# A change to a kernel

A Trainium2 kernel in raw Bass. Each change is traced through the code before it is run; then its result is given, and at the end why.

## The inputs

From the reference program:

~~~python
D_MODEL = 1024
BATCH = 1
SEQ = 128
DEPTH = 2
DEC_BATCH = 1
DEC_SEQ = 512
PAST_LEN = 128
GRID_W = 64
N_BRANCH = 4
BRANCH_W = 256
CONV_W = 3
GQA_HEADS = 4
GQA_KV_HEADS = 2
GQA_GROUP = GQA_HEADS // GQA_KV_HEADS
GQA_HEAD_DIM = 64
RET_HEADS = 4
RET_KEY_DIM = 64
RET_VAL_DIM = 64
RET_CHUNK = 128
DIFF_HEADS = 4
DIFF_HEAD_DIM = 32
Q_BLOCK = 128
ROPE_THETA = 10000.0
EPS = 1e-6
GQA_Q_W = GQA_HEADS * GQA_HEAD_DIM
GQA_KV_W = GQA_KV_HEADS * GQA_HEAD_DIM
RET_QK_W = RET_HEADS * RET_KEY_DIM
RET_V_W = RET_HEADS * RET_VAL_DIM
DIFF_QK_W = DIFF_HEADS * 2 * DIFF_HEAD_DIM
DIFF_V_W = DIFF_HEADS * 2 * DIFF_HEAD_DIM
IN_WIDTHS = (
    BRANCH_W, BRANCH_W, BRANCH_W, BRANCH_W,
    GQA_Q_W, GQA_KV_W, GQA_KV_W, BRANCH_W,
    RET_QK_W, RET_QK_W, RET_V_W, BRANCH_W,
    DIFF_QK_W, DIFF_QK_W, DIFF_V_W, BRANCH_W,
)
IN_W = sum(IN_WIDTHS)
kernel_name = "hybrid_prefix_diffusion_step"
~~~

The reference program's inputs, by name, type and shape:

~~~text
x_prompt: float32 [1, 128, 1024]
x_sample: float32 [1, 512, 1024]
cache_gqa_k: float32 [1, 2, 128, 2, 64]
cache_gqa_v: float32 [1, 2, 128, 2, 64]
cache_diff_k: float32 [1, 2, 128, 4, 2, 32]
cache_diff_v: float32 [1, 2, 128, 4, 64]
state_ret: float32 [1, 2, 2, 4, 64, 64]
c: float32 [1, 1024]
c_ctx: float32 [1024]
w_ada: float32 [2, 1024, 3072]
b_ada: float32 [2, 3072]
norm_gain: float32 [2, 1024]
w_in: float32 [2, 1024, 3840]
conv_w: float32 [2, 3, 256]
gqa_q_gain: float32 [2, 64]
gqa_k_gain: float32 [2, 64]
ret_decay: float32 [2, 2, 4]
diff_lambda: float32 [2, 4, 32]
diff_norm_gain: float32 [2, 64]
w_branch: float32 [2, 4, 256, 1024]
w_mgate: float32 [2, 1024, 4096]
w_out: float32 [2, 1024, 1024]
final_gain: float32 [1024]
~~~

## The kernel

This version passes the check below. Parts that the changes do not touch are left out, as marked.

~~~python
import math
from contextlib import ExitStack
import concourse.bass as bass
import concourse.mybir as mybir
from concourse.alu_op_type import AluOpType as ALU
ACT = mybir.ActivationFunctionType
AX = mybir.AxisListType
F32 = mybir.dt.float32
F32R = mybir.dt.float32r
P = 128
DM = 1024
KT = DM // P
DEPTH = 2
NT = 5
TOK = NT * P
HALF = TOK // 2
GRID_W = 64
RAW = 2
EARLY = 6
EARLY_SLOTS = [2, 3, 4, 5, 1]
CW = 256
WK = KT + 2
EPS = 1e-6
KEYS = 5 * P
CTX_KEYS = 5
O_SCALE = 2.0 ** -30
LAMBDA_INIT = [0.8 - 0.6 * math.exp(-0.3 * l) for l in range(DEPTH)]
A_BG, A_CG, A_IN, A_GATE = 0, 256, 512, 768
B_Q, B_KV, B_GATE = 1024, 1280, 1536
C_Q, C_K, C_V, C_GATE = 1792, 2048, 2304, 2560
D_Q, D_K, D_V, D_GATE = 2816, 3072, 3328, 3584
R_GAIN, R_BADA, R_CONV, R_CTX, R_C, R_END = 0, 16, 64, 76, 84, 92
C_ID, C_ONE, C_RF, C_GF, C_RB, C_GB, C_POS, C_HALF, C_END = 0, 128, 256, 384, 512, 640, 768, 772, 780
ROPE_B, ROPE_D = 4 * 2 * 64, 4 * 2 * 32
class Step:
    def __init__(self, kind, l=0, br="", t=0, h=0, n=0, kt=0, what="", part=0, comps=(), src="", col=0, branch=None,
                 c=0, blk=0, half=0, j=0, pi=0, dest="", b=0, k=0, q=0, of=None):
        self.of = of
        self.kind, self.l, self.br, self.t, self.h, self.n, self.kt = kind, l, br, t, h, n, kt
        self.what, self.part, self.comps, self.src, self.col, self.branch = what, part, comps, src, col, branch
        self.c, self.blk, self.half, self.j, self.pi, self.dest, self.b, self.k, self.q = c, blk, half, j, pi, dest, b, k, q
def spread(main, side):
    out, at = [], 0
    for i, m in enumerate(main):
        out += m
        upto = (i + 1) * len(side) // len(main)
        for s in side[at:upto]:
            out += s
        at = upto
    return out
def staged(rows):
    n = max(g for g, _, _ in rows) + 1
    out = [[] for _ in range(n)]
    for g, _, steps in sorted(rows, key=lambda r: (r[0], r[1])):
        out[g] += steps
    return out
def key_groups(l, br):
    rows = []
    for i, kt in enumerate([0, CTX_KEYS, 1, 2, 3, 4]):
        rows.append((i, 5, [Step("cat", l=l, br=br, what="k", kt=kt)]))
        rows.append((i + 1, 0, [Step("turn", l=l, br=br, what="k", kt=kt)]))
    return staged(rows)
def query_groups(l, br):
    rows = []
    g = 0
    parts = 2 if br == "D" else 1
    for t in range(NT):
        for h in range(4):
            if br == "D" and h % 2 == 0:
                rows.append((g, 6, [Step("cat", l=l, br=br, what="q", t=t, part=h // 2)]))
                rows.append((g + 1, 0, [Step("turn", l=l, br=br, what="q", t=t, part=h // 2)]))
            if br == "B" and h == 0:
                rows.append((g, 6, [Step("cat", l=l, br=br, what="q", t=t, part=0)]))
                rows.append((g + 1, 0, [Step("turn", l=l, br=br, what="q", t=t, part=0)]))
            if br == "D" and t > 0:
                rows.append((g + 2, 9, [Step("map", l=l, br=br, t=t, h=h, comps=[0])]))
                rows.append((g + 3, 9, [Step("map", l=l, br=br, t=t, h=h, comps=[1])]))
                e = g + 3
                g += 2
            else:
                rows.append((g + 2, 9, [Step("map", l=l, br=br, t=t, h=h, comps=list(range(parts)))]))
                e = g + 2
                g += 1
            rows.append((e + 1, 10, [Step("comb", l=l, br=br, t=t, h=h)]))
            e += 2 if br == "B" or t == 0 else 3
            rows.append((e, 2, [Step("pt", l=l, br=br, t=t, h=h)]))
            if h % 2:
                rows.append((e + 1, 1, [Step("pv", l=l, br=br, t=t, h=h)]))
            if h == 3 and br == "D":
                rows.append((e + 2, 3, [Step("oturn", l=l, br=br, t=t)]))
                rows.append((e + 3, 11, [Step("onorm", l=l, br=br, t=t, part=0)]))
                rows.append((e + 5, 11, [Step("onorm", l=l, br=br, t=t, part=1)]))
                rows.append((e + 7, 3, [Step("yturn", l=l, br=br, t=t)]))
    return staged(rows)
# ... lines 95 to 112 left out
def make_plan():
    plan = []
    n_chunk = [0]
    def chunk(l, src, col, branch=None):
        c = Step("load", l=l, n=n_chunk[0], src=src, col=col, branch=branch)
        n_chunk[0] += 1
        return c
    def pieces(c):
        return [Step("split", l=c.l, n=c.n, part=i, of=c) for i in range(4 if c.branch is None else 5)]
    order = [0, 4, 1, 5, 2, 6, 3, 7]
    early = [Step("asplit", l=0, c=c, q=1) for c in order]
    later = [(l, g, kh) for l, g in ((0, 4), (0, 5), (1, 0), (1, 1), (1, 2), (1, 3), (1, 4), (1, 5)) for kh in range(2)]
    for l in range(DEPTH):
        phases = []
        def ysplits(br):
            return [Step("ysplit", l=l, br=br, half=h) for h in range(2)]
        def tok(src, col, dest):
            c = chunk(l, src, col)
            return c, [[Step("ztok", l=l, n=c.n, t=t, dest=dest)] for t in range(NT)]
        def feat(col, dest):
            c = chunk(l, "w_in", col)
            return c, [[Step("zfeat", l=l, n=c.n, blk=b, half=h, dest=dest)] for b in range(2) for h in range(2)]
        def gates(i, pi, q):
            c = chunk(l, "w_mgate", i * DM + q * CW, branch=i)
            return c, [[Step("gate", l=l, n=c.n, blk=b, half=h),
                        Step("branch", l=l, n=c.n, blk=b, half=h, j=2 * q + b, pi=pi)]
                       for b in range(2) for h in range(2)]
        p1 = [tok("w_in", D_K, "dk"), tok("w_in", D_Q, "dq")]
        pa = [feat(A_CG, "cg"), feat(A_IN, "in")]
        p2 = [tok("w_in", D_V, "dv"), feat(D_GATE, "gate"), feat(A_GATE, "agate"), feat(A_BG, "bg")]
        p3 = [gates(0, 0, q) for q in range(4)]
        p4 = [tok("w_in", B_KV, "bkv"), tok("w_in", B_Q, "bq"), feat(B_GATE, "gate")]
        p5 = [gates(3, 1, q) for q in range(4)]
        p6 = [tok("w_in", C_K, "ck"), tok("w_in", C_Q, "cq"), tok("w_in", C_V, "cv"), feat(C_GATE, "gate")]
        p7 = [gates(1, 2, q) for q in range(4)]
        p8 = [gates(2, 3, q) for q in range(4)]
        p9 = []
        for q in range(4):
            c = chunk(l, "w_out", q * CW)
            p9.append((c, [[Step("out", l=l, n=c.n, t=t, q=q)] for t in range(NT)]))
        def units(ch):
            out = []
            for c, us in ch:
                for k, u in enumerate(us):
                    out += [[("chunk", c, 2, 1)] * (k == 0) + [Step("pass", l=l, n=c.n, q=0, of=u[0])], [Step("pass", l=l, n=c.n, q=1, of=u[0])], u]
            return out
        def pair(two):
            (ck, _), (cq, _) = two
            k, q = units(two[:1]), units(two[1:])
            k[0][0], q[0] = ("chunk", ck, 1, 1), q[0][1:]
            q[9] = [("chunk", cq, 1, 1)] + q[9]
            kt, qt = ([sum(x[3 * t:3 * t + 3], []) for t in range(NT)] for x in (k, q))
            out = [kt[0]]
            for t in range(NT - 1):
                out += [kt[t + 1], qt[t]]
            return out + [qt[NT - 1]]
        body = []
        u = units(p1)
        flat = lambda groups: [s for g in groups for s in g]
        if l == 0:
            def quarter(j):
                return [Step("adat", l=0, c=order[2 * j + 1]), Step("scales", l=0, part=j), Step("hquarter", l=0, part=j)]
            for i, c in enumerate(order):
# ... lines 176 to 182 left out
                if i == 7:
                    first = pieces(p1[0][0])
                    for piece in first:
                        piece.k = 1
                    body += first + [Step("lowpart", of=first[p]) for p in (0, 1)]
                body += [Step("hearly", l=0, t=1)] * (i == 4)
                body += [Step("ada", l=0, c=c, of=early[i])]
            body += [Step("xfirst", l=0, t=t) for t in (2, 3, 4)] + [*quarter(3), Step("lowpart", of=first[2]), Step("lowpart", of=first[3]), Step("hturn", l=0, t=1), Step("hstat", l=0, t=2), Step("xscale", l=0, t=2)]
        pr = pair(p1[:2])
        for i, unit in enumerate(pr):
            body += unit
            if l == 0 and i in (1, 3, 5):
                t = 2 + i // 2
                body += [Step("hturn", l=l, t=t)] + [Step("hstat", l=l, t=t + 1), Step("xscale", l=l, t=t + 1)] * (t + 1 < NT)
            if l > 0 and i in (2, 4):
                t = 2 + i // 2
                body += [Step("xscale", l=l, t=t + 1)] * (t + 1 < NT) + [Step("hturn", l=l, t=t)]
        body += [Step("decays")] * (l == 0)
        u = units(pa)
        for t in range(1, NT):
            u[2 * t - 1] = u[2 * t - 1] + [Step("vec", l=l, br="D", t=t, part=1)]
        if l == 0:
            for i in range(4 * DEPTH):
                u[8 + 2 * i] = u[8 + 2 * i] + [Step("mask", l=i // 4, h=i % 4)]
        body += flat(u[:3]) + spread(u[3:], key_groups(l, "D"))
        m = units(p2) + units(p3)
        bg = 15 + 2 * 12
        for i in range(6):
            m[1 + 2 * i] = m[1 + 2 * i] + [Step("conv", l=l, b=i // 3, part=i % 3)]
        for b in range(2):
            m[bg + 2 + 2 * b] = m[bg + 2 + 2 * b] + [Step("conv", l=l, b=b, part=3)]
        m[bg + 11] = m[bg + 11] + [Step("convend", l=l, b=b, half=h) for h in range(2) for b in range(2)] + ysplits("A")
        body += spread(m, query_groups(l, "D"))
        pr = pair(p4[:2])
        pr[0] = pr[0][:2] + ysplits("D") + pr[0][2:]
        for i, unit in enumerate(pr):
            body += unit
            t = i // 2 - 1 if i % 2 == 0 else NT - 1
            if i >= 2 and (i % 2 == 0 or i == 2 * NT - 1):
                body += [Step("vec", l=l, br="B", t=t - 1, part=1)] * (i == 2 * NT - 1)
                body += [Step("vec", l=l, br="B", t=t, part=0)]
            elif i >= 3:
                body += [Step("vec", l=l, br="B", t=i // 2 - 1, part=1)]
        m = units(p4[2:]) + units(p5)
        m[1] = m[1] + [Step("vec", l=l, br="B", t=NT - 1, part=1)]
        body += flat(m[:9]) + spread(m[9:], key_groups(l, "B") + query_groups(l, "B"))
        u = units(p6)
        u[0] = u[0] + ysplits("B")
        body += flat(u[:45])
        body += spread(u[45:] + units(p7), retention_groups(l))
        u = units(p8)
        u[0] = ysplits("C") + [Step("gate_out", l=l)] + u[0]
        for t in range(NT):
            u[2 + 7 * t] = u[2 + 7 * t] + [Step("xload", l=l, t=t)]
        for c in range(2):
            u[36 + 4 * c] = u[36 + 4 * c] + [Step("gate_in", l=l, c=c)]
        for t in range(2):
            u[45 + t] = u[45 + t] + [Step("msplit", l=l, t=t)]
        body += flat(u) + [Step("msplit", l=l, t=2)]
        u = units(p9)
        outs = [u[3 * i + 2][0] for i in range(4 * NT)]
        for i, s in enumerate(outs):
            at = 3 * (i + (s.q < 3)) + 2
            u[at] = u[at] + [Step("square", l=l, t=s.t, q=s.q, of=s)]
        for t in (3, 4):
            u[3 * (t - 3) + 2] = u[3 * (t - 3) + 2] + [Step("msplit", l=l, t=t)]
        body += flat(u[:45])
        for t in range(NT):
            turned = l + 1 < DEPTH and t >= 2
            body += [Step("xscale", l=l + 1, t=0)] * (turned and t == 2)
            body += flat(u[45 + 3 * t:48 + 3 * t])
            body += [Step("xscale", l=l + 1, t=t - 1), Step("hturn", l=l + 1, t=t - 2)] * turned
            if l + 1 < DEPTH:
                body += [Step("scales", l=l + 1)] * (t == 0) + [Step("hstat", l=l + 1, t=t)]
                body += [Step("xout", l=l, t=t)]
            else:
                body += [Step("ynorm", l=l, t=t - 1, part=0)] * (t > 0)
                body += [Step("ynorm", l=l, t=t - 1, part=1)] * (0 < t < NT - 1) + [Step("ystat", l=l, t=t)]
                body += [Step("ynorm", l=l, t=i, part=p) for i, p in ((t - 1, 1), (t, 0), (t, 1))] * (t == NT - 1)
        plan += body
    chunks = [e[1] for e in plan if isinstance(e, tuple)]
    nxt = {c.n: d for c, d in zip(chunks, chunks[1:])}
    out, due, passes = [], [], 0
    for e in plan:
        if isinstance(e, tuple):
            _, c, delay, gap = e
            if later and (c.branch in (1, 2) or (c.src == "w_in" and C_Q <= c.col < D_Q)):
                l, a, kh = later.pop(0)
                load = Step("asplit", l=l, c=a, half=kh)
                due.append((passes + delay + 1, load))
                due += [(passes + delay + 3 + i, Step("adav", l=l, c=a, half=kh, part=i, of=load)) for i in range(4)]
                due += [(passes + delay + (8 + i if len(later) != 4 else 17 + 2 * i), Step("adas", l=l, c=a, half=i)) for i in range(2 * kh)]
            if c.n in nxt:
                due.append((passes + delay, nxt[c.n]))
                for i, piece in enumerate(pieces(nxt[c.n])):
                    piece.k = 1
                    due += [(passes + delay + gap * i, piece), (passes + delay + gap * i + 1 * (delay > 1), Step("lowpart", of=piece))]
            continue
        out.append(e)
        if e.kind == "pass":
            passes += 1
            out += [s for at, s in due if at == passes]
            due = [(at, s) for at, s in due if at > passes]
    assert not later and not due
    return number(out)
def number(plan):
    n = dict.fromkeys(("big", "big_act", "out", "bk", "tg", "tp", "hturn", "to", "sc", "maps", "exps", "rscore",
                       "adat", "adav", "adas", "pieces", "raw", "pow", "es", "head", "comb", "cat", "hstat", "ysplit", "msplit", "mod",
                       "qturn", "kdecay", "qdecay", "ada", "asplit", "vec", "bkd"), 0)
    raw_total = [0] * EARLY
    chunk_used, first_piece = {}, {}
    pieces_of, es_turn, head_to, qslot_sc, last_big = {}, {}, {}, {}, {}
    raws, comb_of, v_tiles = {}, {}, {}
    for s in plan:
        k = s.kind
        s.before = dict(n)
        if k in ("load", "asplit"):
            s.slot = EARLY_SLOTS[n["asplit"] % 5] if s.q == 1 else n["raw"] % RAW
            s.last = raws.get(s.slot)
            raws[s.slot] = s
            raw_total[s.slot] += 32 if k == "load" and s.branch is not None else 16
            s.raw_target = raw_total[s.slot]
            n["raw"] += s.q != 1
            if k == "asplit":
                s.a = n["asplit"]
                n["asplit"] += 1
        if k == "split":
            s.rows = (2 * s.part, 2 * s.part + 2)
            s.used = chunk_used.get(s.n - 2)
            n["pieces"] += 1
            s.of.last_piece = s.piece = n["pieces"]
            if s.part == 0:
                first_piece[s.n] = n["pieces"] - 1
            pieces_of[s.n] = n["pieces"]
        if k == "adav":
            n["adav"] += 2
            s.of.last_use = n["adav"]
        if k == "adas":
            n["adas"] += 1
            s.sc_exp, s.sc_sm = n["exps"], n["rscore"]
        if k == "ada":
            s.a = n["ada"]
            n["ada"] += 1
            assert s.of.a == s.a
        if k in ("ztok", "zfeat", "gate", "out"):
            s.big = n["big"]
            s.bank = s.big % 2
            s.pieces = pieces_of[s.n]
            s.piece0 = first_piece[s.n] if s.n not in chunk_used else None
            s.bank_free = last_big.get(s.bank)
            n["big"] += 1
            chunk_used[s.n] = (n["big"], chunk_used.get(s.n, (0, 0))[1])
            if k == "out":
                n["out"] += 1
                last_big[s.bank] = ("out", n["out"])
            else:
                n["big_act"] += 1
                if k == "ztok" and s.dest in ("dv", "bkv"):
                    v_tiles[(s.l, "D" if s.dest == "dv" else "B", s.t)] = n["big_act"]
                last_big[s.bank] = ("act", n["big_act"])
        if k in ("branch", "ada"):
            s.bk_evac, s.bk_tg = n["bkd"], n["mod"]
            if k == "branch":
                s.bk = n["bk"]
                n["bk"] += 1
                chunk_used[s.n] = (chunk_used[s.n][0], n["bk"])
            if k == "branch" and s.pi == 0:
                n["mod"] = n["tg"]
            else:
                n["bkd"] += 1
        if k == "gate" or (k == "zfeat" and s.dest in ("gate", "agate")):
            s.tg = n["tg"]
            n["tg"] += 1
        if k == "branch":
            s.tg = n["tg"] - 1
            if s.pi == 0:
                n["mod"] = n["tg"]
        if k in ("turn", "pt", "hturn", "rturn") and not (k == "turn" and s.br == "B" and s.what == "q"):
            s.tp = n["tp"]
            s.tp_h = n["hturn"]
            n["tp"] += 1
        if k == "hturn":
            n["hturn"] += 1
        if k in ("pv", "oturn", "yturn", "delta", "rout", "adat") or (k == "turn" and s.br == "B" and s.what == "q"):
            s.to = n["to"]
            n["to"] += 1
        if k in ("map", "rscore"):
            s.sc = n["sc"]
            s.sc_exp, s.sc_sm = n["exps"], n["rscore"]
            n["sc"] += 1
            if k == "map":
                s.map = n["maps"]
                n["maps"] += 1
                s.exp = n["exps"]
                n["exps"] += len(s.comps)
                s.es = n["es"]
                n["es"] += len(s.comps)
                assert all(s.es + c < 4 or s.es + c - 4 in es_turn for c in range(len(s.comps)))
                s.e_free = [es_turn.get(s.es + c - 4, 0) for c in range(len(s.comps))]
            else:
                n["rscore"] += 1
        if k in ("comb", "pt", "pv"):
            mine = [m for m in plan if m.kind == "map" and (m.l, m.br, m.t, m.h) == (s.l, s.br, s.t, s.h)]
            s.es = mine[0].es
            s.exps = mine[-1].exp + len(mine[-1].comps)
        if k == "comb":
            n["comb"] += 1
            comb_of[(s.l, s.br, s.t, s.h)] = n["comb"]
        if k == "pt":
            s.head = n["head"]
# ... lines 393 to 418 left out
        if k in ("hstat", "onorm", "ystat", "vec"):
            if k in ("hstat", "ystat") or (k in ("onorm", "vec") and s.part == 0):
                n["pow"] += 1
            s.pow = n["pow"]
# ... lines 423 to 453 left out
def build(nc, t_in, t_out, x_mid, gate_rows):
    plan = make_plan()
    ctx = ExitStack()
    with ctx:
        def sb(name, shape, dt=F32):
            return ctx.enter_context(nc.sbuf_tensor(name, shape, dt))
        def bank(name, cols=512):
            return ctx.enter_context(nc.psum_tensor(name, [P, cols], F32))
        def sem(name):
            return ctx.enter_context(nc.semaphore(name))
        h_hi = sb("h_hi", [P, KT, TOK], F32R)
        h_lo = sb("h_lo", [P, KT, TOK], F32R)
        w_raw = sb("w_raw", [P, RAW, WK, CW])
        w_hi = sb("w_hi", [P, 2, WK, CW], F32R)
        w_lo = sb("w_lo", [P, 2, WK, CW], F32R)
        merged = sb("merged", [P, KT, TOK])
        za = sb("za", [P, NT, 512])
# ... lines 471 to 473 left out
        ada_sum = nc.alloc_sbuf_tensor_at("ada_sum", [P, 2, 512], F32, offset=k_at + 4 * 6 * P * 4)
        early_raw = nc.alloc_sbuf_tensor_at("early_raw", [P, 3, KT, CW], F32, offset=k_at)
        q_stack = sb("q_stack", [P, 2, 4, P], F32R)
        work = sb("work", [P, 4 * TOK + 2 * TOK + 1024])
# ... lines 478 to 482 left out
        rb = sb("rb", [P, 512])
        ada_rows = sb("ada_rows", [P, CW])
        o_s = sb("o_s", [P, 2, 256])
        cst = sb("cst", [P, 256])
# ... lines 487 to 512 left out
        E, PT, CAT = 0, 4 * TOK, 6 * TOK
# ... lines 514 to 521 left out
        def raw_slot(i):
            return w_raw[:, i, 0:KT, :] if i < RAW else early_raw[:, i - RAW, :, :] if i < 5 else mflat[:, 0:KT * CW].rearrange("p (k n) -> p k n", k=KT)
        def ada_half(s):
            return raw_slot(s.slot).rearrange("p (a b) n -> p a (b n)", b=2)
        def raw_rows(s):
            a, b = s.rows
            return raw_slot(s.of.slot)[:, a:b, :] if b <= KT else w_raw[:, s.of.slot, a:b, :]
        hf = [mflat[:, 2 * DM:3 * DM], mflat[:, 3 * DM:4 * DM]]
        squares = mflat[:, 4 * DM:5 * DM]
# ... lines 531 to 543 left out
        G = [bank("G0"), bank("G1")]
        BK = bank("BK")
        S = bank("S", 1024)
        TP = bank("TP", 1024)
        TO = bank("TO")
# ... lines 549 to 556 left out
        state_in, gain_in = sem("state_in"), sem("gain_in")
        hi_done, lo_done = sem("hi_done"), sem("lo_done")
        big_done, big_evac, out_evac = sem("big_done"), sem("big_evac"), sem("out_evac")
        bk_done, bk_evac, tg_used = sem("bk_done"), sem("bk_evac"), sem("tg_used")
# ... lines 561 to 583 left out
        for s in plan:
            if s.kind == "vec" and s.part == 1 and (s.br, s.t) != ("D", 0):
                vec_index[(s.l, s.br, s.t)] = len(vec_index) + 1
        on_index, yt_index = {}, {}
        for s in plan:
            if s.kind == "onorm" and s.part == 1:
                on_index[(s.l, s.br, s.t)] = len(on_index) + 1
            if s.kind == "yturn":
                yt_index[(s.l, s.br, s.t)] = len(yt_index) + 1
        def raw_chunk(s):
            w = t_in["w_ada" if s.kind == "asplit" else s.src][s.l]
            col = s.c * CW if s.kind == "asplit" else s.col
            return w[:, col:col + CW].rearrange("(k p) c -> p k c", p=P)
        block = ctx.enter_context(nc.Block())
        @block.sync
        def _(sp):
# ... lines 600 to 606 left out
            for s in plan:
                if s.kind in ("load", "asplit"):
                    if s.last and s.last.kind == "load":
                        sp.wait_ge(lo_done, s.last.last_piece)
                    elif s.last and s.last.q == 1:
                        sp.wait_ge(ada_used, s.last.a + 1)
# ... lines 613 to 618 left out
                    sp.dma_start(raw_slot(s.slot), raw_chunk(s)).then_inc(raw_in[s.slot], 16)
                    if s.kind == "load" and s.branch is not None:
                        q = (s.col % DM)
                        sp.dma_start(w_raw[:, s.slot, KT:WK, :],
                                     t_in["w_branch"][s.l, s.branch][:, q:q + CW].rearrange("(k p) c -> p k c", p=P)
                                     ).then_inc(raw_in[s.slot], 16)
                    if s.kind == "load" and s.n == 1:
                        sp.dma_start(shape_c, t_in["consts"][:, C_RF:C_HALF]).then_inc(consts_in, 16)
                        sp.dma_start(lg[:, :, :, :].rearrange("p l a h -> p (l a h)"),
# ... lines 628 to 640 left out
        def _(pool):
# ... lines 642 to 644 left out
            for s in plan:
# ... lines 646 to 689 left out
                if s.kind == "gate_out":
                    pool.wait_ge(to_evac, s.before["to"])
                    pool.wait_ge(as_evac, s.before["adas"])
                    pool.wait_ge(tp_evac, s.before["tp"])
                    pool.wait_ge(cache_out, 16 * 6 * (s.l + 1))
# ... lines 695 to 718 left out
            pool.wait_ge(cache_out, 16 * 6 * DEPTH)
        def kv_view(br, what, src):
            if br == "D":
                c = catb.rearrange("p (m a b d) -> p m a b d", m=8, a=2, b=2)
                if what == "k":
                    x = src.rearrange("p (m d) -> p m d", m=8).unsqueeze(2).broadcast_to([P, 8, 2, 32])
                    return x, c[:, :, 0, :, :], c[:, :, 1, :, :]
                c = catb[:, 0:512].rearrange("p (m a b d) -> p m a b d", m=4, a=2, b=2)
                x = src.rearrange("p (m d) -> p m d", m=4).unsqueeze(2).broadcast_to([P, 4, 2, 32])
                return x, c[:, :, :, 0, :], c[:, :, :, 1, :]
            if what == "k":
                c = catb[:, 0:512].rearrange("p (g w r d) -> p g w r d", g=2, w=2, r=2)
                x = src[:, 0:P].rearrange("p (g d) -> p g d", g=2).unsqueeze(2).broadcast_to([P, 2, 2, 64])
                return x, c[:, :, 0, :, :], c[:, :, 1, :, :]
            c = catb[:, 0:512].rearrange("p (h w d) -> p h w d", h=4, w=2)
            return src.rearrange("p (h d) -> p h d", h=4), c[:, :, 0, :], c[:, :, 1, :]
        def cat_source(s):
            if s.what == "k":
                return kc[:, :] if s.kt == 0 else za[:, 0 if s.kt == CTX_KEYS else s.kt, 256:512]
            return za[:, s.t, 128 * s.part:128 * s.part + 128] if s.br == "D" else za[:, s.t, 0:256]
        def cat_tile(s):
            return s.t if s.what == "q" else 0 if s.kt == CTX_KEYS else s.kt
        def e_slot(i):
            return work[:, E + (i % 4) * TOK:E + (i % 4 + 1) * TOK]
        def p_slot(i):
            return work[:, PT + (i % 2) * TOK:PT + (i % 2 + 1) * TOK]
        def y_source(br):
            return merged[:, 2:4, :] if br == "A" else gy[:, :, :]
        A_SLOT = {"bg": 0, "cg": 2, "in": 4, "agate": 6}
        @block.scalar
        def _(act):
            steps = [0]
            def after(ins):
                steps[0] += 1
                ins.then_inc(act_step, 1)
                act.wait_ge(act_step, steps[0])
            act.wait_ge(cols_ready, 1)
            nc.scalar.activation(tanh_c, cols[:, R_CTX:R_END], ACT.Tanh, scale=0.5).then_inc(tanh_done, 1)
            for s in plan:
# ... lines 758 to 776 left out
                if k == "split":
                    act.wait_ge(raw_in[s.of.slot], s.of.raw_target)
                    if s.n >= 2:
                        for done, count in zip((big_done, bk_done), s.used):
# ... lines 781 to 790 left out
                elif k == "square":
                    act.wait_ge(x_added, s.of.before["out"] + 1)
                    act.wait_ge(yl_done, s.before["ysplit"])
                    act.wait_ge(sq_done, NT + s.of.before["out"])
                    nc.scalar.activation(gflat[:, 0:CW], x_res[s.t][:, s.q * CW:(s.q + 1) * CW], ACT.Square,
                                         accum_out=qsum[:, s.t, s.q:s.q + 1]).then_inc(sq_done, 1)
# ... lines 797 to 830 left out
                elif k in ("ztok", "zfeat", "gate"):
# ... lines 832 to 848 left out
                    if k == "ztok":
# ... lines 850 to 853 left out
                        else:
                            dst = {"dk": za[:, t, 256:512], "dq": za[:, t, 0:256], "dv": zv[:, t, :], "bq": za[:, t, 0:256],
                                   "ck": za[:, t, 256:512], "cq": za[:, t, 0:256], "cv": zv[:, t, :]}[s.dest]
                            scale = {"dq": 32 ** -0.5, "ck": 64 ** -0.5}.get(s.dest, 1.0)
                            nc.scalar.activation(dst, g[:, 0:CW], ACT.Copy, scale=scale).then_inc(big_evac, 1)
                    elif k == "zfeat":
                        half = slice(s.half * HALF, (s.half + 1) * HALF)
# ... lines 861 to 895 left out
                elif k == "map":
# ... lines 897 to 900 left out
                    for i, c in enumerate(s.comps):
# ... lines 902 to 909 left out
                        nc.scalar.activation(dst, src, ACT.Exp, bias=neg_max[:, col:col + 1],
                                             accum_out=e_sum[:, col:col + 1]).then_inc(exp_done, 1)
                elif k == "pt":
                    n = P if s.t == 0 else TOK
# ... lines 914 to 935 left out
        def _(dve):
            steps = [0]
            def after(*ins):
                for i in ins:
                    i.then_inc(dve_step, 1)
                steps[0] += len(ins)
                dve.wait_ge(dve_step, steps[0])
            V = nc.vector
            def ask_rstd(s, src, m, width, scratch, eps=EPS):
                after(V.tensor_tensor(scratch, src, src, ALU.mult))
                dve.wait_ge(pow_done, s.pow - 1)
                after(V.tensor_reduce(msq[:, 0:m], scratch, AX.X, ALU.add))
                V.tensor_scalar(st[:, 0:m], msq[:, 0:m], 1.0 / width, eps, ALU.mult, ALU.add).then_inc(pow_ask, 1)
# ... lines 949 to 959 left out
            for s in plan:
# ... lines 961 to 984 left out
                if k == "lowpart":
                    s = s.of
                    a, b = s.rows
                    dve.wait_ge(hi_done, s.piece)
                    V.tensor_tensor(w_lo[:, s.n % 2, a:b, :], raw_rows(s), w_hi[:, s.n % 2, a:b, :].bitcast(F32), ALU.subtract).then_inc(lo_done, 1)
                if k == "ada":
                    dve.wait_ge(ada_used, s.a + 1)
                    dve.wait_ge(to_done, s.before["to"])
                    V.tensor_copy(ada_rows[:, :], BK[:, 0:CW]).then_inc(bk_evac, 1)
                elif k == "adat":
                    dve.wait_ge(to_done, s.to + 1)
# ... lines 996 to 998 left out
                    V.tensor_tensor(m, m, cols[:, b0:b0 + 2].unsqueeze(2).broadcast_to([P, 2, 2]), ALU.add).then_inc(to_evac, 1)
                elif k == "adav":
                    dve.wait_ge(raw_in[s.of.slot], s.of.raw_target)
                    if s.half == 0 and s.part == 0:
                        dve.wait_ge(as_done, s.before["adas"])
                        dve.wait_ge(sc_done, s.before["sc"])
                    elif s.before["adav"]:
                        dve.wait_ge(ada_added, s.before["adav"])
                    row = ada_half(s.of)[:, s.part, :]
                    for c in range(2):
                        w = cond[:, 4 * s.half + s.part, c:c + 1]
                        if s.half == 0 and s.part == 0:
                            V.tensor_scalar(ada_sum[:, c, :], row, w, None, ALU.mult).then_inc(ada_added, 1)
                        else:
                            V.scalar_tensor_tensor(out=ada_sum[:, c, :], in0=row, scalar=w, in1=ada_sum[:, c, :],
                                                   op0=ALU.mult, op1=ALU.add).then_inc(ada_added, 1)
                elif k == "adas":
                    dve.wait_ge(as_done, s.before["adas"] + 1)
                    b0 = R_BADA + 24 * s.l + 4 * s.c
                    m = mod[:, s.l, 4 * s.c:4 * s.c + 4, s.half:s.half + 1]
                    after(V.tensor_reduce(m, S[:, 512 * s.half:512 * s.half + 512].rearrange("p (b n) -> p b n", b=4), AX.X, ALU.add))
                    V.tensor_tensor(m, m, cols[:, b0:b0 + 4].unsqueeze(2), ALU.add).then_inc(as_evac, 1)
                elif k == "scales":
                    dve.wait_ge(to_evac, s.before["to"])
                    if s.l > 0:
                        dve.wait_ge(as_evac, s.before["adas"])
                        dve.wait_ge(hh_done, NT * s.l)
                    a, b = (0, KT) if s.l else (2 * s.part, 2 * s.part + 2)
# ... lines 1027 to 1076 left out
                elif k == "zfeat" and s.dest in ("gate", "agate"):
# ... lines 1078 to 1080 left out
                    V.scalar_tensor_tensor(out=dst, in0=tg[:, s.tg % 2, :], scalar=1.0, in1=dst, op0=ALU.add,
                                           op1=ALU.mult).then_inc(tg_used, 1)
                elif k == "branch":
                    half = slice(s.half * HALF, (s.half + 1) * HALF)
                    dve.wait_ge(bk_done, s.bk + 1)
# ... lines 1086 to 1156 left out
                elif k == "map":
                    dve.wait_ge(sc_done, s.sc + 1)
                    col, n = s.es % 8, len(s.comps)
                    if s.t == 0:
                        V.tensor_reduce(neg_max[:, col:col + n], S[:, :].rearrange("p (a n) -> p a n", a=2)[:, 0:n, 0:P], AX.X, ALU.max,
                                        negate=True).then_inc(max_ready, 1)
                    else:
                        V.tensor_reduce(neg_max[:, col:col + 1], S[:, :].rearrange("p (a n) -> p a n", a=2)[:, :, 0:HALF], AX.XY, ALU.max,
                                        negate=True).then_inc(max_ready, 1)
                elif k == "comb":
                    col, n = s.es % 8, P if s.t == 0 else TOK
                    inv = e_inv[:, s.t % 2, s.h, :]
                    dve.wait_ge(exp_done, s.exps)
                    if s.br == "B":
                        after(V.reciprocal(inv[:, 0:1], e_sum[:, col:col + 1]))
                        V.tensor_scalar(e_slot(s.es)[:, 0:n], e_slot(s.es)[:, 0:n], inv[:, 0:1], None, ALU.mult).then_inc(comb_done, 1)
                        continue
                    r = ratio[:, s.h:s.h + 1]
                    after(V.reciprocal(inv, e_sum[:, col:col + 2]))
                    after(V.scalar_tensor_tensor(out=r, in0=e_sum[:, col:col + 1], scalar=inv[:, 1:2],
                                                 in1=neg_lam[:, s.l:s.l + 1], op0=ALU.mult, op1=ALU.mult))
                    V.scalar_tensor_tensor(out=e_slot(s.es)[:, 0:n], in0=e_slot(s.es + 1)[:, 0:n], scalar=r, in1=e_slot(s.es)[:, 0:n],
# ... lines 1179 to 1225 left out
                elif k == "delta":
                    dve.wait_ge(tp_done, s.before["tp"])
                    dve.wait_ge(to_done, s.to + 1)
                    src = TO[:, 0:256].rearrange("p (h n) -> p h n", h=4)
                    if s.t == 0:
                        V.tensor_copy(ctx_state, src).then_inc(to_evac, 1)
                    else:
                        c = s.t - 1
                        todo = ([(0, 64, c + 1)] if c < 3 else []) + ([(64, 128, c - 1)] if c > 0 else [])
                        for a, b, to in todo:
                            ins = V.tensor_copy(states[a:b, to, :, :], src[a:b, :, :])
                        ins.then_inc(to_evac, 1)
                elif k == "scan":
# ... lines 1239 to 1267 left out
                elif k == "out":
# ... lines 1269 to 1271 left out
                    if s.before["out"] >= 2:
                        dve.wait_ge(x_added, s.before["out"] - 1)
                    half = slice(s.q * CW, (s.q + 1) * CW)
                    tmp = ra[:, CW * (s.big % 2):CW * (s.big % 2 + 1)]
                    V.tensor_tensor(tmp, G[s.bank][:, 0:CW], gate_bc[:, 0 if s.t == 0 else 1, half], ALU.mult).then_inc(out_evac, 1)
                    dve.wait_ge(out_evac, s.before["out"] + 1)
                    V.tensor_tensor(x_res[s.t][:, half], x_res[s.t][:, half], tmp, ALU.add).then_inc(x_added, 1)
# ... lines 1279 to 1290 left out
        def _(pe):
            mm = nc.tensor.matmul
            def tp_free(s):
                if s.tp:
                    pe.wait_ge(tp_evac, s.tp)
                if s.tp_h:
                    pe.wait_ge(h_half, s.tp_h)
# ... lines 1298 to 1300 left out
            for s in plan:
                k = s.kind
                if k in ("pass", "ztok", "zfeat", "gate", "out"):
                    i = s.q if k == "pass" else 2
                    if k == "pass":
                        s = s.of
                        k = "main"
                    if i == 0 and s.bank_free:
                        pe.wait_ge(big_evac if s.bank_free[0] == "act" else out_evac, s.bank_free[1])
                    if s.kind == "ztok" and s.dest in ("dk", "dq"):
                        pe.wait_ge(hl_done if i else hh_done, NT * s.l + s.t + 1)
                    elif s.kind == "out":
                        pe.wait_ge(ml_done if i else mh_done, NT * s.l + s.t + 1)
                    else:
                        pe.wait_ge(hl_done, NT * (s.l + 1))
                    pe.wait_ge(hi_done, s.pieces if s.piece0 is None or i else s.piece0 + 1)
                    w = s.n % 2
                    token = s.kind in ("ztok", "out")
                    g = G[s.bank]
                    if token:
                        t = slice(s.t * P, (s.t + 1) * P)
                        order = [(h_hi, w_hi), (h_lo, w_hi), (h_hi, w_lo)]
                    else:
                        half = slice(s.half * HALF, (s.half + 1) * HALF)
                        c = slice(s.blk * P, (s.blk + 1) * P)
                        order = [(w_hi, h_hi), (w_hi, h_lo), (w_lo, h_hi)]
                    a, b = order[i]
                    if i == 2:
                        pe.wait_ge(lo_done, s.pieces if s.piece0 is None else s.piece0 + 1)
                    for kt in range(KT):
                        first, last = i == 0 and kt == 0, i == 2 and kt == KT - 1
                        if s.piece0 is not None and kt in (2, 4, 6) and i != 1:
                            pe.wait_ge(lo_done if i else hi_done, s.piece0 + kt // 2 + 1)
                        if token:
                            ins = mm(g[:, 0:CW], a[:, kt, t], b[:, w, kt, :], start=first, stop=last)
                        else:
                            ins = mm(g[:, 0:HALF], a[:, w, kt, c], b[:, kt, half], start=first, stop=last)
                    if i == 2:
                        ins.then_inc(big_done, 1)
                if k == "branch":
                    if s.bk_evac:
                        pe.wait_ge(bk_evac, s.bk_evac)
                    if s.bk_tg:
                        pe.wait_ge(tg_used, s.bk_tg)
                    pe.wait_ge(yl_done, s.before["ysplit"] - 1 + s.half)
                    half = slice(s.half * HALF, (s.half + 1) * HALF)
                    c = slice(s.blk * P, (s.blk + 1) * P)
                    w = s.n % 2
                    for i, (a, b) in enumerate([(w_hi, y_hi), (w_hi, y_lo), (w_lo, y_hi)]):
                        for kt in range(2):
                            ins = mm(BK[:, 0:HALF], a[:, w, KT + kt, c], b[:, kt, half], start=i == 0 and kt == 0, stop=i == 2 and kt == 1)
                    ins.then_inc(bk_done, 1)
                if k == "ada":
                    if s.bk_evac:
                        pe.wait_ge(bk_evac, s.bk_evac)
                    if s.bk_tg:
                        pe.wait_ge(tg_used, s.bk_tg)
                    pe.wait_ge(raw_in[s.of.slot], s.of.raw_target)
                    raw = raw_slot(s.of.slot)
                    for kt in range(KT):
                        r = 32 * (kt % 4)
                        ins = mm(BK[r:r + 32, 0:CW], cond_w[:, 2 * kt:2 * kt + 32], raw[:, kt, :], start=kt < 4, stop=kt >= 4, tile_position=(0, r))
                    ins.then_inc(ada_used, 1)
                elif k == "adat":
                    if s.to:
                        pe.wait_ge(to_evac, s.to)
                    pe.wait_ge(bk_evac, s.before["bkd"])
                    for b in range(2):
                        ins = nc.tensor.transpose(TO[:, b * P:(b + 1) * P], ada_rows[:, b * P:(b + 1) * P], ident)
                    ins.then_inc(to_done, 1)
                elif k == "adas":
                    if s.sc_exp:
                        pe.wait_ge(exp_done, s.sc_exp)
                    if s.sc_sm:
                        pe.wait_ge(sm_done, s.sc_sm)
                    if s.before["adas"] >= 2:
                        pe.wait_ge(as_evac, s.before["adas"] - 1)
                    pe.wait_ge(ada_added, s.before["adav"])
                    for b in range(4):
                        ins = nc.tensor.transpose(S[:, 512 * s.half + b * P:512 * s.half + (b + 1) * P], ada_sum[:, s.half, b * P:(b + 1) * P], ident)
                    ins.then_inc(as_done, 1)
                elif k == "hearly":
                    pe.wait_ge(xs_done, s.t + 1)
                    for kt in range(KT):
                        ins = nc.tensor.transpose(S[:, kt * P:(kt + 1) * P], x_scaled(0, s.t)[:, kt * P:(kt + 1) * P], ident)
                    ins.then_inc(tp_done, 1)
                elif k == "hturn" and (s.l, s.t) != (0, 1):
                    tp_free(s)
                    pe.wait_ge(xs_done, s.l * NT + s.t + 1)
                    for kt in range(KT):
                        at = kt // 2 + 4 * (kt % 2) if (s.l, s.t) == (0, 0) else kt
# ... lines 1392 to 1405 left out
                elif k == "map":
                    if s.sc_exp:
                        pe.wait_ge(exp_done, s.sc_exp)
                    if s.sc_sm:
                        pe.wait_ge(sm_done, s.sc_sm)
                    if s.before["adas"]:
                        pe.wait_ge(as_evac, s.before["adas"])
                    pe.wait_ge(to_evac if s.br == "B" else tp_evac, s.q_need)
                    if s.br == "B" and s.t == 0 and s.h == 0:
# ... lines 1415 to 1433 left out
                elif k == "pv":
# ... lines 1435 to 1441 left out
                    for i, vt in enumerate(tiles):
                        for c in range(2):
                            v = 64 * (s.h - 1 + c) if s.br == "D" else 64 * (s.h // 2)
                            ins = mm(TO[64 * c:64 * c + 64, 0:P], zv[:, vt, v:v + 64], p_slot(s.head + c)[:, i * P:(i + 1) * P],
                                     start=i == 0, stop=i == len(tiles) - 1, tile_position=(0, 64 * c))
                    ins.then_inc(to_done, 1)
                elif k == "oturn":
# ... lines 1449 to 1465 left out
                elif k == "rturn":
                    tp_free(s)
                    pe.wait_ge(qdec_done, NT * s.l + s.t + 1)
                    for i in range(8):
                        src = catb[:, i * P:(i + 1) * P] if i < 4 else za[:, s.t, (i - 4) * P:(i - 3) * P]
                        ins = nc.tensor.transpose(TP[:, i * P:(i + 1) * P], src, ident)
                    ins.then_inc(tp_done, 1)
                elif k == "rscore":
                    if s.sc_exp:
                        pe.wait_ge(exp_done, s.sc_exp)
                    if s.sc_sm:
                        pe.wait_ge(sm_done, s.sc_sm)
                    if s.before["adas"]:
                        pe.wait_ge(as_evac, s.before["adas"])
                    pe.wait_ge(tp_evac, s.before["tp"])
                    for h in range(4):
# ... lines 1482 to 1499 left out
INS = ["x_prompt", "x_sample", "cache_gqa_k", "cache_gqa_v", "cache_diff_k", "cache_diff_v", "state_ret", "c", "c_ctx",
       "w_ada", "b_ada", "norm_gain", "w_in", "conv_w", "gqa_q_gain", "gqa_k_gain", "ret_decay", "diff_lambda",
       "diff_norm_gain", "w_branch", "w_mgate", "w_out", "final_gain"]
OUTS = [("y_prompt", (1, P, DM)), ("y_sample", (1, 4 * P, DM)), ("gqa_k", (1, DEPTH, P, 2, 64)), ("gqa_v", (1, DEPTH, P, 2, 64)),
        ("diff_k", (1, DEPTH, P, 4, 2, 32)), ("diff_v", (1, DEPTH, P, 4, 64)), ("state", (1, DEPTH, 2, 4, 64, 64))]
# ... lines 1505 to 1524 left out
def kernel(**inputs):
# ... lines 1526 to 1531 left out
    t_in = {n: nc.dram_tensor("in_" + n, a.shape, F32, kind="ExternalInput").ap() for n, a in arrays.items()}
    t_out = {n: nc.dram_tensor("out_" + n, shape, F32, kind="ExternalOutput").ap() for n, shape in OUTS}
    x_mid = nc.dram_tensor("x_mid", (NT * P, DM), F32, kind="Internal").ap()
    gate_rows = nc.dram_tensor("gate_rows", (DEPTH, 2, DM), F32, kind="Internal").ap()
# ... lines 1536 to 1539 left out
~~~

## The check

Each version is built for the chip and then run in the instruction-level simulator with its race detector on. The run must end, and the outputs must be finite and agree with the reference within bounds. A version can fail by a data race, a semaphore race, a deadlock, NaN or inf, wrong values, a read of memory that it has not written, or a refusal by the build. The simulator fills memory that was never written with NaN and refuses most reads of bytes that still belong to an earlier tile. The race detector takes semaphore waits and drains, with what follows from them, as order. Queue order serves between TensorE's matmuls and transposes, except in the row-tile case below; on another engine it does not order a compute instruction's write after an earlier compute instruction's read, whatever the distance. It also counts as data races, when nothing orders them, two engines on one PSUM bank and 32-partition quadrant, reads included; two matmuls from different row tiles of one tiling mode into one bank and quadrant; and two Pool instructions in which different Q7 cores both read or both write the same 16 partitions, the cores being counted from each operand's start partition. A wait on an engine's compute instruction covers its earlier compute instructions. Most reads of SBUF or PSUM bytes last written under another tensor's name are refused, padding included.

## Change 1, to the kernel above

~~~diff
--- before.py
+++ after.py
@@ -225,7 +225,7 @@
                 body += [Step("vec", l=l, br="B", t=i // 2 - 1, part=1)]
         m = units(p4[2:]) + units(p5)
         m[1] = m[1] + [Step("vec", l=l, br="B", t=NT - 1, part=1)]
-        body += flat(m[:9]) + spread(m[9:], key_groups(l, "B") + query_groups(l, "B"))
+        body += flat(m[:12]) + spread(m[12:], key_groups(l, "B") + query_groups(l, "B"))
         u = units(p6)
         u[0] = u[0] + ysplits("B")
         body += flat(u[:45])
@@ -266,12 +266,14 @@
     for e in plan:
         if isinstance(e, tuple):
             _, c, delay, gap = e
-            if later and (c.branch in (1, 2) or (c.src == "w_in" and C_Q <= c.col < D_Q)):
+            host = (c.src == "w_in" and C_Q <= c.col < D_Q) or c.branch == 1 or \
+                (c.branch == 2 and c.col % (2 * CW) == 0) or (c.src == "w_out" and c.col < 2 * CW)
+            if later and host:
                 l, a, kh = later.pop(0)
                 load = Step("asplit", l=l, c=a, half=kh)
                 due.append((passes + delay + 1, load))
-                due += [(passes + delay + 3 + i, Step("adav", l=l, c=a, half=kh, part=i, of=load)) for i in range(4)]
-                due += [(passes + delay + (8 + i if len(later) != 4 else 17 + 2 * i), Step("adas", l=l, c=a, half=i)) for i in range(2 * kh)]
+                due += [(passes + 7 + 1 * i, Step("adav", l=l, c=a, half=kh, part=i, of=load)) for i in range(4)]
+                due += [(passes + 13 + i, Step("adas", l=l, c=a, half=i)) for i in range(2 * kh)]
             if c.n in nxt:
                 due.append((passes + delay, nxt[c.n]))
                 for i, piece in enumerate(pieces(nxt[c.n])):
~~~

### Trace

1. The diff, hunk by hunk.
   - Hunk 1: in branch B, the first 12 units of `m` run bare instead of 9, and the key and query groups spread over the rest. It shifts cat, turn, map, comb, pt and pv (S, TP, TO, e slots) against gate and branch units.
   - Hunk 2a: a new `host` predicate picks which chunks carry an `asplit`. It touches raw slots, `raw_in`, `later` and `ada_sum`.
   - Hunk 2b: `adav` moves to passes+7+i and `adas` to passes+13+i. The special case `len(later) != 4` goes. It touches `ada_sum`, S, `ada_added`, `as_done`, `as_evac` and `mod`.

2. Hunk 1. `units(p4[2:])` has 4 units of 3 entries, 12, and p5 adds 48, so `m` has 60. `m[:12]` is all of the B gate chunk. Key groups give 7 and query groups reach g=24, so 25; 32 groups go over 48 entries. `upto=(i+1)*32//48` gives 0, 1, 2 at i=0, 1, 2, then 16 at i=23 and 32 at i=47. Nothing is dropped. The vec at `m[1]` still precedes every cat, and the gates now all precede the pv steps. Side order is unchanged, so the assertion about `es_turn` sees the same sequence. `number` recomputes each `before`. `ysplits("B")` comes in p6, after `m[59]`.

3. Does the host count fit `later`? It has 8 pairs by 2 halves, 16. Layer 0: C_K, C_Q, C_V, C_GATE (4); branch 1 (4); branch 2 has col 2048+256q, divisible by 512 at q=0, 2 (2); w_out col 0, 256 (2). That is 12. Layer 1 hosts the last four in its C chunks. `assert not later and not due` holds, as those steps fall due long before the end.

4. Are the results ready for their readers? Layer 0 pops (0,4),(0,5) in C, and `gate_out` stands at p8. Layer 0's twelfth is (1,3,kh=1), at w_out q=1. With its marker at pass M, adas fall at M+13, M+14. Chunk q=3 starts at M+20; `scales` for l=1 follows its first token, pass M+22. All 12 adas precede it, and it waits `as_evac` for `s.before["adas"]`. Layer 1's (1,5) adas land 14 passes after C_GATE's marker, inside p7, before `gate_out`.

5. Can a new `adav` with half 0, part 0 overwrite `ada_sum` before the adas of the previous pair are placed? A kh=1 host at P puts adas at P+13, P+14. The next host is at least 8 passes later (feature or gate chunk), so its adav is at P+15 or more; a token chunk gives P+17. In p8, q=2 is at P0+16 with adas at P0+29, P0+30, and w_out q=0 at P0+32 has adav at P0+39. Plan order holds, and `dve.wait_ge(as_done, s.before["adas"])` makes it execution order. Later parts wait `ada_added`, which covers both c values.

6. Raw slots. Consecutive hosts give load A at P+2, asplit B at P+3, load A at P+10. That load waits `lo_done` for five pieces split at P+2..P+6, with low parts by P+7. The next asplit in B follows adav P+7..P+10. Now the new pattern, p8 q=0, 1, 2: load A (2), asplit B (3), load A (10), load B (18), asplit A (19). Load B reuses the asplit slot, whose adavs are at 7..10. Asplit A follows the low parts of the load at 10, finished by 15. No wait points forward. The SP wait for a previous late asplit lies in left-out lines 613 to 618; `last_use` is set by `number` and its meaning does not move. `raw_target` follows slot totals, so the DMA counts stay right.

7. Does `ada_sum`, which overlays the key area, meet another tenant in p9? Before the change the twelfth host was p8 q=3, with adas at its marker+19 and +21, which is p9 passes 11 and 13. The accumulated rows thus had to survive every msplit, the last msplits being at passes 2 and 4. No new kind of writer starts between pass 13 and 24; hstat begins past pass 30. Layer 1's key turns come after; a writer waiting for their transposes also covers the earlier adas on TensorE. In C, the first adav waits `sc_done`, so B maps have read their keys.

8. S. `adas` waits `exp_done`, `sm_done` and, from the third on, `as_evac` at before-1, which frees the same 512-column half. The two halves are separate 2 KiB banks, so VectorE reading one while TensorE writes the other does not collide, as the Trainium skill's PSUM page states the rule by bank and quadrant. `map` and `rscore` wait `as_evac` for all earlier adas. In p9 the printed steps use G, not S. Every count waited for is incremented earlier in plan order, so the move into later retention units closes no cycle. The retention group bodies are left out.

9. The last adas at p9 pass 24 updates `mod[:, 1, ...]`, while layer 0's gate rows were taken from `mod[:, 0, ...]` columns at p8. These are disjoint.

10. Weighing: no fault is found in host count, deadlines, slots or banks. The riskiest new access is the adav write of `ada_sum` during w_out; `dve.wait_ge(as_done, s.before["adas"])` orders it after its last readers, and the earlier lifetime of the same bytes into p9 speaks for the alias. The forecast is a pass, with residual doubt in the left-out aliases and SP waits.

Verdict before the run: it passes the check (chance of passing: 87 in 100).

### Result

The version failed with a data race.

~~~text
RaceCondition: Single-core race (core 0)
READ(w_lo) without proper synchronization with prior op WRITE(w_lo) which is DVE instruction #449, but this READ is only synchronized with DVE instructions through #447.
Prior Instruction I-4728 : DVE TensorTensor wait:S[hi_done]>=69 out=[dt.float32r@w_lo_set+4608:[[5120, 128], [1, 512]]] in=[dt.float32@w_raw_set+4608:[[5120, 128], [1, 512]], dt.float32@w_hi_set+4608:[[5120, 128], [1, 512]]] op=AluOpType.subtract  update:S[lo_done]++1
Current Instruction I-11009 :  PE Matmult out=[dt.float32@BK_set:[[512, 128], [1, 320]]] in=[dt.float32r@y_hi_set:[[1280, 128], [1, 320]], dt.float32r@w_lo_set+4608:[[5120, 128], [1, 128]]] start_tensor_calc=False stop_tensor_calc=False tile_size=(128, 128) tile_position=(0, 0) 
~~~

## Trying a fix

The message has PE reading w_lo at offset 4608 into BK while DVE #449, the subtraction waiting hi_done>=69, is uncovered; PE holds DVE only through #447. Layer 0 has 32 pieces before p3, 20 in p3 and 12 in p4, so 65 to 69 belong to p5's first gate chunk. Offset 4608 is 2560 + 8 * 256: slot 1, row KT, piece 69. The chunk's first gate unit has piece0 = 64 and waits lo_done only to 68 at kt 6; the branch step has no lo_done wait. With m[:12] bare, no key turn precedes that branch; formerly one did, and its wait likely covered #449. The flat/spread line exposed the gap. A repair must order the fifth low piece before every branch. A wait in branch serves all gate chunks without delaying gate's rows 0 to 7.

~~~diff
--- before.py
+++ after.py
@@ -358,4 +358,5 @@
         if k == "branch":
             s.tg = n["tg"] - 1
+            s.pieces = pieces_of[s.n]
             if s.pi == 0:
                 n["mod"] = n["tg"]
@@ -1346,4 +1347,5 @@
                         pe.wait_ge(tg_used, s.bk_tg)
                     pe.wait_ge(yl_done, s.before["ysplit"] - 1 + s.half)
+                    pe.wait_ge(lo_done, s.pieces)
                     half = slice(s.half * HALF, (s.half + 1) * HALF)
                     c = slice(s.blk * P, (s.blk + 1) * P)
~~~

The branch now waits for lo_done 69 in the failing case, and for its own chunk's last piece everywhere else. Gate chunks have low parts at passes 3 to 7 after the previous marker, ahead of their first branch, so pieces_of is complete and no wait points forward. Each lowpart adds one in piece order, so the count is exact. The remaining risk is another order that the old placement supplied, especially in left-out retention or SP lines. Chance of passing: 80 in 100.

The patched version passed the check.

The run confirms the added `lo_done` wait; the patched version was not run on a chip. It is a cure and keeps the whole change: where a chunk's other gates already waited, it adds no order. It gives up only an overlap, the first branch running beside the fifth subtraction. Two key turns formerly stood before that branch. That a wait of theirs covered the write rests on left-out lines, as "likely" says.

## Why change 1 failed

The deciding rule is the check's: order between VectorE and TensorE comes from waits, and a wait covers no later instruction. The Trainium skill's architecture page also calls unsynchronised access by two engines a real hazard, so a chip could read stale `w_lo` (not run). Before the change, the first `turn` consumed a `cat` planned after the `lowpart`; its wait, in left-out lines, likely protected the read.

The trace in hindsight. Step 2 failed. It had the right arithmetic, `upto` 0, 1, 2 at i=0, 1, 2, but concluded only that "Nothing is dropped" and checked consumers of the side steps. It never listed what TensorE waits on before the first p5 branch.

The printed `branch` code waited on `bk_evac`, `tg_used` and `yl_done` only. Comparing 51 entries with 48 would have shown that the turns moved: three side groups used to precede `m[14]`, two of them with a `turn`; with `m[12:]` only the first `cat` group does.

Step 10 therefore ranked `ada_sum` as the riskiest place. Its list of host count, deadlines, slots and banks leaves out the `w_lo` reads, and its forecast of a pass falls. Step 3's count holds: 12 hosts in layer 0, 4 in layer 1. Step 6 followed the low parts only as readers of raw slots, not as writers of `w_lo`.

To carry over. When a schedule change moves side steps away from main units, list for each remaining matmul every piece it reads and the wait that covers it, including the last piece of a chunk. An ordering borrowed from a moved step's wait goes with that step.
